# A change to a kernel

A Trainium2 kernel in raw Bass. Each change is traced through the code before it is run; then its result is given, and at the end why.

## The inputs

From the reference program:

~~~python
D_MODEL = 1024
BATCH = 1
SEQ = 512
DEPTH = 2
N_A_LAYERS = DEPTH // 2
N_B_LAYERS = DEPTH - N_A_LAYERS
CONV_KERNEL = 31
HEAD_DIM = 64
N_HEADS = D_MODEL // HEAD_DIM
DILATED_GROUPS = ((128, 1), (512, 4), (2048, 16))
N_DGROUPS = len(DILATED_GROUPS)
GROUP_WIDTH = N_HEADS * HEAD_DIM
BLOCK = 128
ROPE_THETA = 10000.0
N_EXPERT_GROUPS = 4
EXPERTS_PER_GROUP = 4
N_EXPERTS = N_EXPERT_GROUPS * EXPERTS_PER_GROUP
TOP_K_INNER = 2
D_EXPERT = D_MODEL // 2
EPS = 1e-6
kernel_name = "yoco_conformer_dilated_attn_hmoe"
_drawn_inputs = setup_inputs
def setup_inputs(seed: int = 0) -> dict:
    key = jax.random.key(seed)
    ks = jax.random.split(key, 24)
    f32 = jnp.float32
    D = D_MODEL
    def nrm(k, shape, fan_in):
        return jax.random.normal(k, shape, f32) * (fan_in ** -0.5)
    def gain(k, shape):
        return 1.0 + 0.05 * jax.random.normal(k, shape, f32)
    def bias(k, shape):
        return 0.02 * jax.random.normal(k, shape, f32)
    return {
        "x": jax.random.normal(ks[0], (BATCH, SEQ, D), f32),
        "a_norm": gain(ks[1], (N_A_LAYERS, D)),
        "a_w_in": nrm(ks[2], (N_A_LAYERS, D, 2 * D), D),
        "a_b_in": bias(ks[3], (N_A_LAYERS, 2 * D)),
        "a_w_dw": nrm(ks[4], (N_A_LAYERS, CONV_KERNEL, D), CONV_KERNEL),
        "a_b_dw": bias(ks[5], (N_A_LAYERS, D)),
        "a_ln_g": gain(ks[6], (N_A_LAYERS, D)),
        "a_ln_b": bias(ks[7], (N_A_LAYERS, D)),
        "a_w_out": nrm(ks[8], (N_A_LAYERS, D, D), D),
        "a_b_out": bias(ks[9], (N_A_LAYERS, D)),
        "kv_norm": gain(ks[10], (D,)),
        "w_kv": nrm(ks[11], (D, 2 * N_DGROUPS * GROUP_WIDTH), D),
        "b_norm": gain(ks[12], (N_B_LAYERS, D)),
        "b_w_q": nrm(ks[13], (N_B_LAYERS, D, N_DGROUPS * GROUP_WIDTH), D),
        "b_w_o": nrm(ks[14], (N_B_LAYERS, GROUP_WIDTH, D), GROUP_WIDTH),
        "ffn_norm": gain(ks[15], (DEPTH, D)),
        "router_group": nrm(ks[16], (DEPTH, D, N_EXPERT_GROUPS), D),
        "router_expert": nrm(ks[17], (DEPTH, N_EXPERT_GROUPS, D, EXPERTS_PER_GROUP), D),
        "w_gate": nrm(ks[18], (DEPTH, N_EXPERTS, D, D_EXPERT), D),
        "w_up": nrm(ks[19], (DEPTH, N_EXPERTS, D, D_EXPERT), D),
        "w_down": nrm(ks[20], (DEPTH, N_EXPERTS, D_EXPERT, D), D_EXPERT),
        "final_norm": gain(ks[21], (D,)),
    }
def setup_inputs(seed=0):
    import zlib
    import numpy as np
    out = dict(_drawn_inputs(seed))
    spreads = {}
    factors = {'kv_norm': 3.571, 'b_norm': 8.0}
    for name, (base, spread) in spreads.items():
        noise = np.random.default_rng([zlib.crc32(name.encode()), seed]).standard_normal(out[name].shape)
        drawn = base * np.exp(spread * noise) if base else spread * noise
        out[name] = __import__('jax').numpy.asarray(drawn.astype(out[name].dtype))
    for name, factor in factors.items():
        out[name] = (out[name] * factor).astype(out[name].dtype)
    return out
~~~

## The kernel

This version passes the check below. Parts that the changes do not touch are left out, as marked.

~~~python
from contextlib import ExitStack
import concourse.bass as bass
from concourse import mybir
ALU = mybir.AluOpType
ACT = mybir.ActivationFunctionType
AX = mybir.AxisListType.X
F32 = mybir.dt.float32
F32R = mybir.dt.float32r
BF16 = mybir.dt.bfloat16
U16 = mybir.dt.uint16
U32 = mybir.dt.uint32
I32 = mybir.dt.int32
P = 128
D = 1024
T = 512
NT = T // P
KT = D // P
CONV = 31
PAD = CONV - 1
HEAD = 64
NP_HEADS = D // HEAD // 2
NG = 3
E = 16
# ... lines 24 to 28 left out
XB = 8
SLOTS = E + XB
NOWHERE = 8 * T
# ... lines 32 to 41 left out
V_NORM = {"a": 0, "f0": 8, "kv": 16, "q": 24, "f1": 32}
NORM_COLS = 40
PREV, OWN, PHASE, OWN_T, PREV_T, PHASE_T = range(6)
C_BIN, C_BDW, C_LNG, C_LNB, C_ONE, C_TAP, C_WDW = 0, 16, 48, 56, 64, 96, 192
# ... lines 46 to 48 left out
        self.eng, self.sem, self.n, self.base = eng, sem, 0, 0
    def mark(self, ins):
        ins.then_inc(self.sem, 1)
        self.n += 1
    def wait(self, back=0):
        self.eng.wait_ge(self.sem, self.base + self.n - back)
    def step(self, ins):
        self.mark(ins)
        self.wait()
# ... lines 58 to 64 left out
class Count:
    def __init__(self, sem, keys, per):
        self.sem = sem
        self.before = {k: sum(per[:i]) for i, k in enumerate(keys)}
    def at(self, key, n):
        return self.before[key] + n
# ... lines 71 to 80 stand in the diff
        def sem(name):
            return ctx.enter_context(nc.semaphore(name))
        base = (nc.sbuf_base + 63) // 64 * 64
        def at(name, kib, shape, dt=F32):
            return nc.alloc_sbuf_tensor_at(name, shape, dt, offset=base + int(kib * 1024))
        X = at("X", 0, [P, NT, D])
        HT = at("HT", 16, [P, KT, T])
        HTQ = at("HTQ", 32, [P, KT, T])
        WR = at("WR", 48, [P, 6 * 4096])
        WO = at("WO", 144, [P, KT, D])
        SC = at("SC", 176, [P, 7680])
# ... lines 92 to 120 left out
        vT = at("vT", 203.5, [P, T])
# ... lines 122 to 128 stand in the diff
            for d in dims:
                n *= d
            ap = buf[:, at:at + n]
            if len(dims) == 2:
                return ap.rearrange("p (a b) -> p a b", a=dims[0])
            if len(dims) == 3:
                return ap.rearrange("p (a b c) -> p a b c", a=dims[0], b=dims[1])
            if len(dims) == 4:
                return ap.rearrange("p (a b c d) -> p a b c d", a=dims[0], b=dims[1], c=dims[2])
            return ap
# ... lines 139 to 172 left out
        xgT = [cut(SC, 2 * D + b * D, KT, P) for b in range(2)]
        sil = cut(SC, 4096, F)
        hid = cut(SC, 4608, F)
# ... lines 176 to 182 stand in the diff
            n = 1
            for d in dims:
                n *= d
            ap = cut(HTQf, o, *dims)
            o += n
            return ap.bitcast(dt) if dt != F32 else ap
# ... lines 189 to 200 left out
        both = cut(HTQf, o, NT * E // 2).bitcast(BF16).rearrange("p (a b) -> p a b", a=NT)
# ... lines 202 to 208 stand in the diff
        col4 = rs(2 * NT, MAXC)
# ... lines 210 to 220 left out
        last_i = rs(2, dt=I32)
        two_i = rs(2, dt=I32)
# ... lines 223 to 229 stand in the diff
        limits = rs(MAXC + 1)
        xcols = rs(XB)
# ... lines 232 to 262 stand in the diff
        half = KT // 2
        sq_done = Count(sem("sq_done"), norms, [NT] * 5)
        eps_set = sem("eps_set")
        std_ready = Count(sem("std_ready"), norms, [NT] * 5)
        xn_ready = Count(sem("xn_ready"), norms, [NT] * 4 + [0])
# ... lines 268 to 274 stand in the diff
        lead_done = Count(sem("lead_done"), ("w_in", "w_out"), [KT, KT])
# ... lines 276 to 281 left out
        silu_lead, silu_trail = sem("silu_lead"), sem("silu_trail")
# ... lines 283 to 288 stand in the diff
        logit_mm = Count(sem("logit_mm"), L2, [1] * 2)
        gdiff = Count(sem("gdiff"), L2, [1] * 2)
        gexp_done = Count(sem("gexp_done"), L2, [2] * 2)
        both_ready = Count(sem("both_ready"), L2, [1] * 2)
        rank_mm = Count(sem("rank_mm"), L2, [1] * 2)
        routed = Count(sem("routed"), L2, [1] * 2)
        hot_ready = Count(sem("hot_ready"), L2, [1] * 2)
# ... lines 296 to 301 stand in the diff
        wg_in = [[sem(f"wg_in{l}{b}") for b in range(2)] for l in L2]
        wu_in = [[sem(f"wu_in{l}{b}") for b in range(2)] for l in L2]
        wd_in = [[sem(f"wd_in{l}{b}") for b in range(2)] for l in L2]
        gate_mm = [sem(f"gate_mm{l}") for l in L2]
        up_mm = [sem(f"up_mm{l}") for l in L2]
        hT_mm = [sem(f"hT_mm{l}") for l in L2]
        down_mm = [sem(f"down_mm{l}") for l in L2]
        sil_done = [sem(f"sil_done{l}") for l in L2]
        hid_done = [sem(f"hid_done{l}") for l in L2]
        hidT_done = [sem(f"hidT_done{l}") for l in L2]
        y_done = [sem(f"y_done{l}") for l in L2]
# ... lines 313 to 324 stand in the diff
        fin_in, y_ready, out_stored = sem("fin_in"), sem("y_ready"), sem("out_stored")
# ... lines 326 to 331 left out
        def _(sp):
# ... lines 333 to 349 left out
            sp.wait_ge(silu_trail, KT)
# ... lines 351 to 356 stand in the diff
                    sp.wait_ge(wout_mm, 2 * NT)
# ... lines 358 to 366 left out
                last = sp.value_load(last_i[0:1, 0:1], min_val=E // 2 - 1, max_val=(E + XB) // 2 - 1)
                two = sp.value_load(two_i[0:1, 0:1], min_val=0, max_val=1)
# ... lines 369 to 376 left out
                with sp.Fori(1, last) as i:
                    expert_loads(i, (0, 1), 2 * i - 1)
# ... lines 379 to 398 stand in the diff
                for u in range(9):
                    sp.wait_ge(wl_done, 9 * i + (u + 1))
                    unit(a["w_qkv"][bass.ds(9 * i + (u + NU), 1), :, :].rearrange("e p n -> (e p) n"), u % NU)
            for m in range(9 * (NP_HEADS - 1) + NU, 9 * NP_HEADS + KT):
                sp.wait_ge(wl_done, m - NU + 1)
# ... lines 404 to 415 stand in the diff
            sp.wait_ge(out_stored, NT * 16)
        @block.gpsimd
        def _(pool):
# ... lines 419 to 427 left out
            pool.wait_ge(xn_ready.sem, xn_ready.at("a", NT))
            pool.wait_ge(ht_dve.sem, ht_dve.at("a", KT))
            for n in range(NT):
# ... lines 431 to 436 stand in the diff
                for b in range(2):
                    nc.gpsimd.memset(xg[b], 0.0).then_inc(iota_done.sem, 1)
                pool.wait_ge(iota_done.sem, iota_done.at(l, 4))
                def gather(b, n):
                    nc.gpsimd.tensor_copy(scol[b], src_ids[:, bass.ds(2 * n + b, 1)]).then_inc(scol_done[l], 1)
# ... lines 442 to 444 left out
                    nc.gpsimd.tensor_tensor(idle[:, :], ident[:, 0:1], ident[:, 0:1], ALU.mult)
                    pool.indirect_dma_start(xg[b], None, xn_dram[l], bass.IndirectOffsetOnAxis(ap=scol[b], axis=0),
# ... lines 447 to 457 stand in the diff
                pool.wait_ge(routed.sem, routed.at(l, 1))
                last = pool.value_load(last_i[0:1, 0:1], min_val=E // 2 - 1, max_val=(E + XB) // 2 - 1)
                two = pool.value_load(two_i[0:1, 0:1], min_val=0, max_val=1)
                before = pool.value_load(last_i[0:1, 1:2], min_val=E // 2 - 2, max_val=(E + XB) // 2 - 2)
                def stored(n):
                    for b in range(2):
                        pool.wait_ge(y_stored[l][b], n * 16)
                    nc.gpsimd.tensor_tensor(spare[:, 7:8], ident[:, 0:1], ident[:, 0:1], ALU.mult).then_inc(y_free[l], 1)
                def pair(i, more):
                    if not isinstance(i, int):
                        stored(i)
                    for b in range(2):
                        if more:
                            pool.wait_ge(gathered[l][b], (i + 2) * 16)
                            gather(b, i + 2)
                        scatter(b, i)
# ... lines 474 to 479 stand in the diff
                pair(before, False)
                stored(last)
                scatter(0, last)
# ... lines 483 to 497 stand in the diff
                for t in range(6):
                    dst, g = (Qh, t) if t < 3 else (Kh, t - 3)
                    pool.wait_ge(rope_ab_done, 6 * i + (t + 1))
# ... lines 501 to 511 left out
        def _(act):
# ... lines 513 to 516 left out
            act.dma_start(b_out_sb, a["b_out"].to_broadcast([P, D])).then_inc(bout_in, 16)
            act.dma_start(rt.rearrange("p a b -> p (a b)"), a["router"][0]).then_inc(rt_in.sem, 16)
            def norm_act(k):
# ... lines 520 to 525 stand in the diff
                if k == "a":
# ... lines 527 to 546 left out
                if k == "a":
                    leading_in(0)
                    for kt in range(KT):
                        act.wait_ge(xT_ready.sem, xT_ready.at(k, kt + 1))
                        nc.scalar.activation(turned(HTh[:, kt, :]), in_phases(PS[kt][:, :]), ACT.Copy,
                                             scale=vn[:, V_NORM[k] + kt:V_NORM[k] + kt + 1]).then_inc(ht_act.sem, 1)
# ... lines 553 to 628 left out
            for c in range(KT):
                act.wait_ge(ln_n, c + 1)
                nc.scalar.activation(SL[:, c, :].rearrange("p (t s) -> p s t", s=PH), HTQ[:, c, :].rearrange("p (s t) -> p s t", s=PH),
                                     ACT.Silu, bias=cv[:, C_LNB + c:C_LNB + c + 1],
                                     scale=cv[:, C_LNG + c:C_LNG + c + 1]).then_inc(silu_done, 1)
                act.wait_ge(silu_done, c + 1)
                nc.scalar.activation(HTh[:, c, :], SL[:, c, :], ACT.Copy).then_inc(silu_lead, 1)
            def moe_act(l):
# ... lines 637 to 640 left out
                def lead(src, dst, w_in, done, n):
                    act.wait_ge(w_in, n * 16)
                    for q in range(2):
                        kts = slice(q * KT // 2, (q + 1) * KT // 2)
# ... lines 645 to 661 left out
                two = act.value_load(two_i[0:1, 0:1], min_val=0, max_val=1)
                last = act.value_load(last_i[0:1, 0:1], min_val=E // 2 - 1, max_val=(E + XB) // 2 - 1)
                def pair(i, more):
                    def silu_gate(b):
                        act.wait_ge(gate_mm[l], 2 * i + (b + 1))
                        act.wait_ge(hid_done[l], 2 * i + (b + 1))
                        nc.scalar.activation(sil, PS[0][:, :], ACT.Silu).then_inc(sil_done[l], 1)
# ... lines 669 to 676 stand in the diff
                        up_lead(1, i + 1, 2 * i + 1)
                        silu_gate(1)
                        gate_lead(0, i + 2, 2 * i + 2)
                        rows_lead(0, i + 2)
                        up_lead(0, i + 2, 2 * i + 2)
                        store_y(0)
                        rows_lead(1, i + 2)
                        store_y(1)
                    else:
                        with act.If(two > 0):
                            gate_lead(1, i + 1, 2 * i + 1)
                            up_lead(1, i + 1, 2 * i + 1)
                            silu_gate(1)
                        store_y(0)
                        with act.If(two > 0):
                            store_y(1)
# ... lines 693 to 748 left out
        def _(dve):
# ... lines 750 to 755 left out
            def norm_dve(k, update=None):
                if update:
                    update(0)
                for n in range(NT):
                    if update and n + 1 < NT:
                        update(n + 1)
                    one = slice(n, n + 1)
                    dve.wait_ge(std_ready.sem, std_ready.at(k, n + 1))
                    steps.step(V.reciprocal(rstd[:, one], rstd[:, one]))
                    if k == "out":
                        if n == 0:
                            dve.wait_ge(fin_in, 16)
                        V.scalar_tensor_tensor(XN[k][:, n, :], X[:, n, :], rstd[:, one], fin_g, ALU.mult, ALU.mult).then_inc(y_ready, 1)
                    else:
                        V.tensor_scalar(XN[k][:, n, :], X[:, n, :], rstd[:, one], None, ALU.mult).then_inc(xn_ready.sem, 1)
                if k == "out":
                    return
                if k == "kv":
                    trailing(0, 1)
                    for n, (q, kt) in enumerate(KV_ORDER):
                        if n in (6, 10):
                            trailing(n // 4, n // 4 + 1)
                        dst, hi, v = (HQl, HQh, V_NORM["q"]) if q else (HTl, HTh, V_NORM["kv"])
                        dve.wait_ge(ht_act.sem, ht_act.at(k, n + 1))
                        V.scalar_tensor_tensor(dst[:, kt, :], PS[kt][:, :], vn[:, v + kt:v + kt + 1], hi[:, kt, :].bitcast(F32),
                                               ALU.mult, ALU.subtract).then_inc(ht_dve.sem, 1)
                elif k == "a":
                    for kt in range(KT):
                        if kt == 2:
                            trailing_in(0)
                        dve.wait_ge(ht_act.sem, ht_act.at(k, kt + 1))
                        V.scalar_tensor_tensor(turned(HTal[:, kt, :]), in_phases(PS[kt][:, :]), vn[:, V_NORM[k] + kt:V_NORM[k] + kt + 1],
                                               turned(HTh[:, kt, :].bitcast(F32)), ALU.mult, ALU.subtract).then_inc(ht_dve.sem, 1)
                else:
                    for kt in range(1, KT, 2):
                        dve.wait_ge(xT_ready.sem, xT_ready.at(k, kt + 1))
                        V.tensor_scalar(HT[:, kt, :], PS[kt][:, :], vn[:, V_NORM[k] + kt:V_NORM[k] + kt + 1], None, ALU.mult).then_inc(ht_dve.sem, 1)
# ... lines 793 to 798 left out
            def spread(c):
                i, n = BY_BANDS.index(c), PH * LAGS * PH
                if i >= 2:
                    dve.wait_ge(conv_mm, i - 1)
                V.tensor_tensor(band[i % 2][:, :, :, :].rearrange("p q m (r c) -> p (q m r) c", r=PH),
                                cv[:, C_ONE:C_ONE + CB].rearrange("p (o c) -> p o c", o=1).to_broadcast([P, n, CB]),
                                cv[:, C_WDW + i * n:C_WDW + (i + 1) * n].rearrange("p (n o) -> p n o", o=1).to_broadcast([P, n, CB]),
                                ALU.mult)
# ... lines 807 to 893 left out
            for c in range(KT + 2):
                if c < KT:
                    V.tensor_tensor(HTQ[:, c, :], HTQ[:, c, :], lnstd, ALU.mult).then_inc(ln_n, 1)
                if c >= 2:
# ... lines 898 to 900 left out
                    V.tensor_tensor(HTl[:, c - 2, :], SL[:, c - 2, :], HTh[:, c - 2, :].bitcast(F32), ALU.subtract).then_inc(silu_trail, 1)
            def projected(n, mm, k):
                for h in range(2):
                    dve.wait_ge(mm, 2 * n + h + 1)
                    ins = V.tensor_tensor(X[:, n, h * 512:(h + 1) * 512], X[:, n, h * 512:(h + 1) * 512], PS[2 * n + h][:, :], ALU.add)
# ... lines 906 to 916 stand in the diff
                return ap.to_broadcast(list(shape))
            def first_max(values, top1, onehot, scratch):
# ... lines 919 to 923 left out
            def routing(l):
# ... lines 925 to 936 left out
                w4 = what.rearrange("p (k n) s -> p k n s", k=2)
# ... lines 938 to 949 stand in the diff
                V_g = V.tensor_tensor(gexp, lgrp, bc(gmax, P, NT, EG), ALU.subtract)
# ... lines 951 to 969 left out
                def spread(ap, pat, *shape, **kw):
                    return ap.rearrange(pat, **kw).to_broadcast(list(shape))
# ... lines 972 to 987 left out
                steps.step(V.tensor_tensor(col4, col4, inblk, ALU.mult))
                steps.step(V.tensor_reduce(col, col4, AX, ALU.add))
# ... lines 990 to 1007 stand in the diff
                                           spread(eidx, "p (o e) -> p o e", P, XB * (MAXC - 1), E, o=1), ALU.mult))
                steps.step(V.tensor_reduce(blk_f, match.rearrange("p x c e -> p x (c e)"), AX, ALU.add))
# ... lines 1010 to 1028 left out
            def moe_dve(l):
                routing(l)
                two = dve.value_load(two_i[0:1, 0:1], min_val=0, max_val=1)
                last = dve.value_load(last_i[0:1, 0:1], min_val=E // 2 - 1, max_val=(E + XB) // 2 - 1)
                gain = vn[:, V_NORM[f"f{l}"]:V_NORM[f"f{l}"] + KT]
                def trail(raw, hi, lo, lead_done, done, m):
                    for q in range(2):
                        kts = slice(q * KT // 2, (q + 1) * KT // 2)
# ... lines 1037 to 1048 left out
                def rows_trail(b, m):
                    dve.wait_ge(xh_done[l], m + 1)
                    V.tensor_tensor(xgl[b][:, :, :], xgT[b], xgh[b][:, :, :].bitcast(F32), ALU.subtract).then_inc(xl_done[l], 1)
                gate_trail(0, 0)
                for b in range(2):
                    copy_xgT(b, 1)
# ... lines 1055 to 1061 stand in the diff
                        V.tensor_tensor(hid, PS[1][:, :], sil, ALU.mult).then_inc(hid_done[l], 1)
                    def copy_hidT(b):
                        dve.wait_ge(hT_mm[l], 2 * i + (b + 1))
                        if b == 1:
                            dve.wait_ge(down_mm[l], 2 * i + 1)
                        V.tensor_copy(hidT.rearrange("p a b -> p (a b)"), PS[2][:, :]).then_inc(hidT_done[l], 1)
# ... lines 1068 to 1073 stand in the diff
                        gate_trail(0, 2 * i + 2)
                        rows_trail(0, 2 * i + 2)
                        hidden(1)
                        copy_hidT(1)
                        up_trail(0, 2 * i + 2)
                        copy_xgT(1, i + 2)
                        rows_trail(1, 2 * i + 3)
                        dve.wait_ge(down_mm[l], 2 * i + 2)
                    else:
                        with dve.If(two > 0):
                            gate_trail(1, 2 * i + 1)
                        hidden(0)
                        with dve.If(two > 0):
                            up_trail(1, 2 * i + 1)
                        copy_hidT(0)
# ... lines 1089 to 1102 stand in the diff
                steps.enter(i, per)
                for t in range(6):
                    tab = 2 if t < 3 else 0
                    src = PS[t % 2]
                    dve.wait_ge(unit_mm, 9 * i + (t + 1))
# ... lines 1108 to 1152 left out
            for c in range(KT):
                dve.wait_ge(oTh_done, c + 1)
                V.tensor_tensor(HQl[:, c, :], oT[:, c, :], HQh[:, c, :].bitcast(F32), ALU.subtract).then_inc(oTl_done, 1)
# ... lines 1156 to 1165 stand in the diff
            def norm_pe(k):
                if k in ("f0", "f1"):
                    pe.wait_ge(x_upd.sem, x_upd.at(k, NT))
                for n in range(NT):
                    pe.wait_ge(xn_ready.sem, xn_ready.at(k, n + 1))
# ... lines 1171 to 1258 left out
            def moe_pe(l):
# ... lines 1260 to 1268 left out
                for n in range(NT + 1):
                    for m in range(min(n + 1, NT)):
                        ins = M.matmul(PS[1][:, n * E:(n + 1) * E], before_b if m == n else ones_b, both[:, m, :],
                                       start=m == 0, stop=m == min(n, NT - 1))
# ... lines 1273 to 1279 stand in the diff
                two = pe.value_load(two_i[0:1, 0:1], min_val=0, max_val=1)
# ... lines 1281 to 1287 stand in the diff
                    ins.then_inc(xgT_mm[l][b], 1)
# ... lines 1289 to 1299 left out
                def pair(i, more):
# ... lines 1301 to 1311 left out
                    def down(b):
                        pe.wait_ge(wd_in[l][b], (i + 1) * 16)
                        pe.wait_ge(hidT_done[l], 2 * i + (b + 1))
                        pe.wait_ge(y_done[l], 2 * i + (b + 1))
                        for h in range(2):
                            for ft in range(FT):
# ... lines 1318 to 1325 stand in the diff
                        transpose_rows(0, i + 2)
# ... lines 1327 to 1331 left out
                    else:
# ... lines 1333 to 1337 left out
                        down(0)
# ... lines 1339 to 1345 stand in the diff
            norm_pe("kv")
            def prepared(q, kt):
                pe.wait_ge(ht_dve.sem, ht_dve.at("kv", KV_ORDER.index((q, kt)) + 1))
            with pe.Fori(0, NP_HEADS) as i:
# ... lines 1350 to 1353 left out
                for t in range(6):
                    hi, lo, g = (HQh, HQl, t) if t < 3 else (HTh, HTl, t - 3)
                    if t == 3:
                        pe.wait_ge(ht_act.sem, ht_act.at("kv", 2 * KT))
                        pe.wait_ge(ht_dve.sem, ht_dve.at("kv", 2 * KT))
# ... lines 1359 to 1365 left out
                    for kt in range(KT):
# ... lines 1367 to 1369 left out
                        M.matmul(PS[t % 2][:, :], whk, hi[:, kt, :], start=kt == 0, stop=False)
# ... lines 1371 to 1389 stand in the diff
                        ins = M.transpose(PS[2 + g % 2][:, n * P:(n + 1) * P], vT[:, tile_of(g, n)], ident[:, :])
# ... lines 1391 to 1444 left out
                def weigh(h):
                    pe.wait_ge(v_done, 3 * i + 3)
                    O = PS[3 - h]
                    for s, parts in enumerate((
# ... lines 1449 to 1453 left out
                        for g, n, at, w in parts:
                            queries = slice(n * P, n * P + w) if g == 0 else tile_of(g, n)
                            ins = M.matmul(O[:, queries], Vs[:, g, n, h, :], Pm[h][:, s * 512 + at:s * 512 + at + w],
# ... lines 1457 to 1465 stand in the diff
                values(2)
# ... lines 1467 to 1509 left out
    scale = np.float32(HEAD ** -0.5)
# ... lines 1511 to 1536 left out
    kv = f["w_kv"].reshape(P, KT, 2, NG, NP_HEADS, P)
# ... lines 1538 to 1557 left out
~~~

## The check

Each version is built for the chip and then run in the instruction-level simulator with its race detector on. The run must end, and the outputs must be finite and agree with the reference within bounds. A version can fail by a data race, a semaphore race, a deadlock, NaN or inf, wrong values, a read of memory that it has not written, or a refusal by the build. The simulator fills memory that was never written with NaN and refuses most reads of bytes that still belong to an earlier tile.

## Change 1, to the kernel above

~~~diff
--- before.py
+++ after.py
@@ -71,10 +71,9 @@
 def build_program(nc, a):
     x, out = a["x"], a["out"]
     xn_dram = [nc.dram_tensor(f"xn_dram{l}", (T, D), F32).ap() for l in range(2)]
-    y_dram = [nc.dram_tensor(f"y_dram{l}", (2 * T, D), F32).ap() for l in range(2)]
     u_dram = nc.dram_tensor("u_dram", (KT, P, T), F32).ap()
     c_dram = nc.dram_tensor("c_dram", (KT, P, T), F32).ap()
-    x_dram = nc.dram_tensor("x_dram", (T, D), F32).ap()
+    x_dram = [nc.dram_tensor(f"x_dram{l}", (T + P, D), F32).ap() for l in range(2)]
     with ExitStack() as ctx:
         def sb(name, shape, dt=F32):
             return ctx.enter_context(nc.sbuf_tensor(name, shape, dt))
@@ -122,7 +121,7 @@
         PS = [ctx.enter_context(nc.psum_tensor(f"PS{b}", [P, 512], F32)) for b in range(8)]
         c16b = c16[:, :].bitcast(BF16)
         ident_b, before_b, ones_b = c16b[:, 0:P], c16b[:, P:2 * P], c16b[:, 2 * P:3 * P]
-        HTf = HT[:, :, :].rearrange("p a b -> p (a b)")
+        Xf = X[:, :, :].rearrange("p a b -> p (a b)")
         HTQf = HTQ[:, :, :].rearrange("p a b -> p (a b)")
         def cut(buf, at, *dims):
             n = 1
@@ -176,7 +175,6 @@
         hidT = cut(SC, 5120, FT, P)
         yst = [cut(SC, 5632 + b * D, D) for b in range(2)]
         rt = cut(SC, 7680 - KT * (EG + E), KT, EG + E)
-        yg = [cut(HTf, 0, NT, D), cut(SC, 0, NT, D)]
         o = 0
         def rs(*dims, dt=F32):
             nonlocal o
@@ -202,7 +200,8 @@
         o += NT * E // 2
         rank = rs(NT, E)
         count = rs(E)
-        wt = [rs(NT, 1) for _ in range(2)]
+        wt_all = rs(2 * NT)
+        wt = [wt_all[:, k * NT:(k + 1) * NT].rearrange("p (n o) -> p n o", o=1) for k in range(2)]
         rk = rs(2 * NT)
         ge = rs(2 * NT, MAXC + 1)
         inblk = rs(2 * NT, MAXC)
@@ -223,7 +222,7 @@
         parity = rs(4)
         slot_ids = rs(SLOTS, dt=U32)
         src_ids = rs(SLOTS, dt=U32)
-        src_f = rs(SLOTS)
+        gcol = [rs(1) for _ in range(2)]
         scol = [rs(1, dt=U32) for _ in range(2)]
         dcol = [rs(1, dt=U32) for _ in range(2)]
         ones48 = rs(MAXC - 1, E)
@@ -232,31 +231,36 @@
         tie_w = rs(EG)
         eidx = rs(E)
         assert o <= 4096
-        o = 4096
+        o = 0
         def ms(*dims, dt=F32):
             nonlocal o
             n = 1
             for d in dims:
                 n *= d
             w = n * mybir.dt.size(dt) // 4
-            ap = SC[:, o:o + w]
+            ap = Xf[:, o:o + w]
             o += w
             ap = ap.bitcast(dt) if dt != F32 else ap
             names = "abcd"[:len(dims)]
             return ap if len(dims) == 1 else ap.rearrange(f"p ({' '.join(names)}) -> p {' '.join(names)}", **dict(zip(names, dims)))
         seq_i, seq = ms(P, dt=I32), ms(P)
         part_i = ms(2 * NT, dt=I32)
-        what = ms(2 * NT, 4)
+        what = ms(2 * NT, 3)
         rk_hot = ms(2 * NT, P, dt=BF16)
         col_hot = ms(2 * NT, SLOTS)
-        col_what = ms(2 * NT, 4, SLOTS, dt=BF16)
-        found = ms(4, SLOTS)
-        assert o <= 5632
+        col_what = ms(2 * NT, 3, SLOTS, dt=BF16)
+        found = ms(3, SLOTS)
+        token, empty, gates = ms(SLOTS), ms(SLOTS), ms(SLOTS)
+        unused_row = ms(1)
+        wt_rest = ms(2 * NT)
+        wt_parts = ms(2 * NT, 3)
+        col_wt = ms(2 * NT, 3, SLOTS, dt=BF16)
+        assert o <= 4096
         Kh = [KQ[:, h, :, :] for h in range(2)]
         Qh = [KQ[:, 2 + h, :, :] for h in range(2)]
         Pm = [Pm2[:, h * 1920:(h + 1) * 1920] for h in range(2)]
         masks_b = masks[:, :, :].bitcast(BF16)
-        fin_g = cut(WR, 5 * 4096, D)
+        fin_g = cut(WR, 4096, D)
         x_in = [sem(f"x_in{n}") for n in range(NT)]
         const_in, cvec_in, bout_in, wout_in = sem("const_in"), sem("cvec_in"), sem("bout_in"), sem("wout_in")
         norms = ("a", "f0", "kv", "f1", "out")
@@ -268,7 +272,7 @@
         xT_ready = Count(sem("xT_ready"), norms, [KT] * 4 + [0])
         ht_act = Count(sem("ht_act"), norms, [KT, half, 2 * KT, half, 0])
         ht_dve = Count(sem("ht_dve"), norms, [KT, half, 2 * KT, half, 0])
-        x_upd = Count(sem("x_upd"), norms, [0] + [NT] * 4)
+        x_upd = Count(sem("x_upd"), norms, [0, NT, 0, NT, 0])
         v_steps, p_steps = sem("v_steps"), sem("p_steps")
         win_in = [sem(f"win_in{b}") for b in range(2)]
         u_mm, sig_done, glu_done, conv_mm, yph_done = (sem(s) for s in ("u_mm", "sig_done", "glu_done", "conv_mm", "yph_done"))
@@ -283,6 +287,10 @@
         conv_init = sem("conv_init")
         L2 = range(2)
         xn_stored = Count(sem("xn_stored"), L2, [NT * 16] * 2)
+        x_stored = Count(sem("x_stored"), L2, [NT * 16] * 2)
+        wt_hot = Count(sem("wt_hot"), L2, [1] * 2)
+        wt_mm = Count(sem("wt_mm"), L2, [1] * 2)
+        gates_ready = Count(sem("gates_ready"), L2, [1] * 2)
         rt_in = Count(sem("rt_in"), L2, [16] * 2)
         iota_done = Count(sem("iota_done"), L2, [4] * 2)
         src_ready = Count(sem("src_ready"), L2, [1] * 2)
@@ -296,6 +304,7 @@
         slots_mm = Count(sem("slots_mm"), L2, [1] * 2)
         scol_done = [sem(f"scol_done{l}") for l in L2]
         dcol_done = [sem(f"dcol_done{l}") for l in L2]
+        gcol_done = [sem(f"gcol_done{l}") for l in L2]
         gathered = [[sem(f"gathered{l}{b}") for b in range(2)] for l in L2]
         xgT_mm = [[sem(f"xgT_mm{l}{b}") for b in range(2)] for l in L2]
         xgT_done = [[sem(f"xgT_done{l}{b}") for b in range(2)] for l in L2]
@@ -313,12 +322,11 @@
         gh_done, gl_done, uh_done, ul_done, xh_done, xl_done, y_free = (
             [sem(f"{name}{l}") for l in L2] for name in ("gh_done", "gl_done", "uh_done", "ul_done", "xh_done", "xl_done", "y_free"))
         y_stored = [[sem(f"y_stored{l}{b}") for b in range(2)] for l in L2]
-        y_back = [sem(f"y_back{n}") for n in range(NT)]
         att_const, masks_in = sem("att_const"), sem("masks_in")
         wu_raw = [sem(f"wu_raw{s}") for s in range(NU)]
         wh_done, wl_done, unit_mm, att_init = (sem(s) for s in ("wh_done", "wl_done", "unit_mm", "att_init"))
         pairs_done, row_done = sem("pairs_done"), sem("row_done")
-        rope_ab_done, hi_done, oTh_done, oTl_done, x_spilled = (sem(s) for s in ("rope_ab_done", "hi_done", "oTh_done", "oTl_done", "x_spilled"))
+        rope_ab_done, hi_done, oTh_done, oTl_done = (sem(s) for s in ("rope_ab_done", "hi_done", "oTh_done", "oTl_done"))
         rope_done, v_done = (sem(s) for s in ("rope_done", "v_done"))
         s1_mm, max_done, row_mm, vT_done, v_mm = (sem(s) for s in ("s1_mm", "max_done", "row_mm", "vT_done", "v_mm"))
         s2_mm, exp_done, pv_mm, oT_done, wo_mm = (sem(s) for s in ("s2_mm", "exp_done", "pv_mm", "oT_done", "wo_mm"))
@@ -351,6 +359,8 @@
             expert_load(0, 1, 1, wu, "w_up", wu_in)
             def moe_sp(l):
                 for n in range(NT):
+                    sp.wait_ge(x_upd.sem, x_upd.at(f"f{l}", n + 1))
+                    sp.dma_start(x_dram[l][n * P:(n + 1) * P, :], X[:, n, :]).then_inc(x_stored.sem, 16)
                     sp.wait_ge(xn_ready.sem, xn_ready.at(f"f{l}", n + 1))
                     sp.dma_start(xn_dram[l][n * P:(n + 1) * P, :], XN[f"f{l}"][:, n, :]).then_inc(xn_stored.sem, 16)
                 if l == 0:
@@ -379,20 +389,19 @@
                 expert_loads(last, (0,), 2 * before + 1)
                 with sp.If(two > 0):
                     expert_loads(last, (1,), 2 * before + 1)
+                if l == 1:
+                    sp.wait_ge(gate_mm[1], 2 * last + two + 1)
+                    sp.dma_start(fin_g, a["final_norm"].to_broadcast([P, D])).then_inc(fin_in, 16)
                 sp.wait_ge(y_stored[l][0], (last + 1) * 16)
                 sp.wait_ge(y_stored[l][1], seconds)
                 for n in range(NT):
-                    for k in range(2):
-                        sp.dma_start(yg[k][:, n, :], y_dram[l][k * T + n * P:k * T + (n + 1) * P, :]).then_inc(y_back[n], 16)
+                    sp.dma_start(X[:, n, :], x_dram[l][n * P:(n + 1) * P, :]).then_inc(x_in[n], 16)
             moe_sp(0)
             def unit(src, s):
                 sp.dma_start(wraw[:, s, :], src).then_inc(wu_raw[s], 16)
             for m in range(NU):
                 unit(a["w_qkv"][m], m)
             sp.dma_start(rope_t[:, :, :], a["rope"]).then_inc(att_const, 16)
-            for n in range(NT):
-                sp.wait_ge(x_upd.sem, x_upd.at("kv", n + 1))
-                sp.dma_start(x_dram[n * P:(n + 1) * P, :], X[:, n, :]).then_inc(x_spilled, 16)
             sp.wait_ge(xT_ready.sem, xT_ready.at("kv", KT))
             sp.dma_start(masks[:, :, :].rearrange("p a b -> p (a b)"), a["masks"]).then_inc(masks_in, 16)
             with sp.Fori(0, NP_HEADS - 1) as i:
@@ -404,12 +413,11 @@
                 unit(a["w_qkv"][m] if m < 9 * NP_HEADS else a["w_o"][m - 9 * NP_HEADS], m % NU)
             sp.wait_ge(s1_mm, 8 * NP_HEADS)
             for n in range(NT):
-                sp.dma_start(X[:, n, :], x_dram[n * P:(n + 1) * P, :]).then_inc(x_in[n], 16)
+                sp.dma_start(X[:, n, :], x_dram[0][n * P:(n + 1) * P, :]).then_inc(x_in[n], 16)
             sp.wait_ge(oT_done, 2 * NP_HEADS)
             sp.dma_start(rt.rearrange("p a b -> p (a b)"), a["router"][1]).then_inc(rt_in.sem, 16)
             sp.wait_ge(wo_mm, 2 * NT)
             moe_sp(1)
-            sp.dma_start(fin_g, a["final_norm"].to_broadcast([P, D])).then_inc(fin_in, 16)
             for n in range(NT):
                 sp.wait_ge(y_ready, n + 1)
                 sp.dma_start(out[0, n * P:(n + 1) * P, :], XN["out"][:, n, :]).then_inc(out_stored, 16)
@@ -431,6 +439,7 @@
                 nc.gpsimd.tensor_tensor(X[:, n, :], X[:, n, :], b_out_sb, ALU.add).then_inc(bout_added, 1)
             def moe_pool(l):
                 pool.wait_ge(xn_stored.sem, xn_stored.at(l, NT * 16))
+                pool.wait_ge(x_stored.sem, x_stored.at(l, NT * 16))
                 pool.wait_ge(xT_ready.sem, xT_ready.at(f"f{l}", KT))
                 nc.gpsimd.iota(seq_i, pattern=[[1, P]], base=0, channel_multiplier=0).then_inc(iota_done.sem, 1)
                 nc.gpsimd.iota(part_i, pattern=[[0, 2 * NT]], base=0, channel_multiplier=1).then_inc(iota_done.sem, 1)
@@ -447,11 +456,14 @@
                                             bounds_check=T - 1, oob_is_err=False).then_inc(gathered[l][b], 16)
                 def scatter(b, n):
                     nc.gpsimd.tensor_copy(dcol[b], slot_ids[:, bass.ds(2 * n + b, 1)]).then_inc(dcol_done[l], 1)
+                    nc.gpsimd.tensor_copy(gcol[b], gates[:, bass.ds(2 * n + b, 1)]).then_inc(gcol_done[l], 1)
                     pool.wait_ge(y_done[l], 2 * n + (b + 2))
                     pool.wait_ge(dcol_done[l], 2 * n + (b + 1))
+                    if b == 1:
+                        pool.wait_ge(y_stored[l][0], (n + 1) * 16)
                     nc.gpsimd.tensor_tensor(idle[:, :], ident[:, 0:1], ident[:, 0:1], ALU.mult)
-                    pool.indirect_dma_start(y_dram[l], bass.IndirectOffsetOnAxis(ap=dcol[b], axis=0), yst[b], None,
-                                            bounds_check=2 * T - 1, oob_is_err=False).then_inc(y_stored[l][b], 16)
+                    pool.indirect_dma_start(x_dram[l], bass.IndirectOffsetOnAxis(ap=dcol[b], axis=0), yst[b], None,
+                                            bounds_check=T + P - 1, oob_is_err=True, compute_op=ALU.add).then_inc(y_stored[l][b], 16)
                 pool.wait_ge(src_ready.sem, src_ready.at(l, 1))
                 for b in range(2):
                     gather(b, 0)
@@ -474,6 +486,7 @@
                 for b in range(2):
                     pool.wait_ge(gathered[l][b], 16)
                     gather(b, 1)
+                pool.wait_ge(gates_ready.sem, gates_ready.at(l, 1))
                 pair(0, True)
                 with pool.Fori(1, before) as i:
                     pair(i, True)
@@ -483,15 +496,11 @@
                 with pool.If(two > 0):
                     scatter(1, last)
             moe_pool(0)
-            pool.wait_ge(down_mm[0], E)
-            for n in range(NT):
-                pool.wait_ge(y_back[n], 32)
+            pool.wait_ge(xn_ready.sem, xn_ready.at("kv", NT))
             steps.step(nc.gpsimd.memset(Vs[:, :, :, :, :], 1.0))
             steps.step(nc.gpsimd.memset(KQ[HEAD:P, :, :, :], 0.0))
             for h in range(2):
                 steps.step(nc.gpsimd.memset(Kh[h][HEAD:HEAD + 1, :, :], 1.0))
-            pool.wait_ge(x_spilled, NT * 16)
-            pool.wait_ge(xn_ready.sem, xn_ready.at("kv", NT))
             steps.step(nc.gpsimd.memset(QKh[HEAD:P, :, :, :].bitcast(F32), 0.0))
             nc.gpsimd.memset(idle[:, :], 0.0).then_inc(att_init, 1)
             with pool.Fori(0, NP_HEADS) as i:
@@ -520,6 +529,8 @@
                 def square(n):
                     if k == "a":
                         act.wait_ge(x_in[n], 16)
+                    elif k in ("kv", "out"):
+                        act.wait_ge(x_in[n], 32 if k == "kv" else 64)
                     else:
                         act.wait_ge(x_upd.sem, x_upd.at(k, n + 1))
                     nc.scalar.activation(XN[k][:, n, :], X[:, n, :], ACT.Square, accum_out=ss[:, n:n + 1]).then_inc(sq_done.sem, 1)
@@ -669,8 +680,9 @@
                     def store_y(b):
                         act.wait_ge(down_mm[l], 2 * i + (b + 1))
                         act.wait_ge(y_free[l], i + 1)
-                        nc.scalar.activation(yst[b][:, 0:512], PS[3][:, :], ACT.Copy)
-                        nc.scalar.activation(yst[b][:, 512:1024], PS[4][:, :], ACT.Copy).then_inc(y_done[l], 1)
+                        act.wait_ge(gcol_done[l], 2 * i + (b + 1))
+                        nc.scalar.activation(yst[b][:, 0:512], PS[3][:, :], ACT.Copy, scale=gcol[b])
+                        nc.scalar.activation(yst[b][:, 512:1024], PS[4][:, :], ACT.Copy, scale=gcol[b]).then_inc(y_done[l], 1)
                     silu_gate(0)
                     if more:
                         gate_lead(1, i + 1, 2 * i + 1)
@@ -906,11 +918,6 @@
                     steps.mark(ins) if h == 0 else ins.then_inc(x_upd.sem, 1)
                 steps.wait()
                 dve.wait_ge(x_upd.sem, x_upd.at(k, n + 1))
-            def combined(n, l):
-                dve.wait_ge(y_back[n], 32 * (l + 1))
-                steps.step(V.scalar_tensor_tensor(X[:, n, :], yg[0][:, n, :], wt[0][:, n, :], X[:, n, :], ALU.mult, ALU.add))
-                V.scalar_tensor_tensor(X[:, n, :], yg[1][:, n, :], wt[1][:, n, :], X[:, n, :], ALU.mult, ALU.add).then_inc(x_upd.sem, 1)
-                dve.wait_ge(x_upd.sem, x_upd.at(("kv", "out")[l], n + 1))
             dve.wait_ge(bout_added, NT)
             norm_dve("f0", lambda n: projected(n, wout_mm, "f0"))
             def bc(ap, *shape):
@@ -938,12 +945,11 @@
                 steps.mark(V.memset(w4[:, :, :, 0:1], 1.0))
                 for n in range(NT):
                     steps.mark(V.memset(w4[:, :, n, 1:2], float(n)))
-                for k in range(2):
-                    steps.mark(V.memset(w4[:, k, :, 3:4], float(k)))
                 dve.wait_ge(iota_done.sem, iota_done.at(l, 2))
                 steps.mark(V.tensor_copy(seq, seq_i))
                 steps.mark(V.tensor_copy(what[:, :, 2:3], part_i.rearrange("p (k o) -> p k o", o=1)))
                 dve.wait_ge(logit_mm.sem, logit_mm.at(l, 1))
+                steps.mark(V.tensor_scalar(unused_row, what[:, 0, 2:3], float(T), None, ALU.add))
                 steps.step(V.tensor_copy(lg, PS[0][:, 0:NT * (EG + E)].rearrange("p (n e) -> p n e", n=NT)))
                 lgrp, lexp = lg[:, :, 0:EG], lg[:, :, EG:EG + E]
                 first_max(lgrp, gmax, gsel, gsum)
@@ -990,18 +996,17 @@
                 steps.mark(V.tensor_tensor(rk_hot, spread(rk, "p (k o) -> p k o", P, 2 * NT, P, o=1), spread(seq, "p (o j) -> p o j", P, 2 * NT, P, o=1), ALU.is_equal))
                 steps.step(V.tensor_tensor(col_hot, spread(col, "p (k o) -> p k o", P, 2 * NT, SLOTS, o=1),
                                            spread(seq[:, 0:SLOTS], "p (o c) -> p o c", P, 2 * NT, SLOTS, o=1), ALU.is_equal))
-                V.tensor_tensor(col_what, spread(col_hot, "p k (o c) -> p k o c", P, 2 * NT, 4, SLOTS, o=1),
-                                spread(what, "p k (s o) -> p k s o", P, 2 * NT, 4, SLOTS, o=1), ALU.mult).then_inc(hot_ready.sem, 1)
+                V.tensor_tensor(col_what, spread(col_hot, "p k (o c) -> p k o c", P, 2 * NT, 3, SLOTS, o=1),
+                                spread(what, "p k (s o) -> p k s o", P, 2 * NT, 3, SLOTS, o=1), ALU.mult).then_inc(hot_ready.sem, 1)
                 steps.mark(V.tensor_scalar(nover, pos[:, MAXC - 1, E - 1:E], float(E - 1), None, ALU.subtract))
                 steps.step(V.tensor_tensor(match.rearrange("p x c e -> p x (c e)"), spread(pos[:, 1:, :], "p (o c) e -> p o (c e)", P, XB, (MAXC - 1) * E, o=1),
                                            spread(xcols, "p (x o) -> p x o", P, XB, (MAXC - 1) * E, o=1), ALU.is_equal))
                 dve.wait_ge(slots_mm.sem, slots_mm.at(l, 1))
-                steps.step(V.tensor_copy(found, PS[2][:, 0:4 * SLOTS].rearrange("p (s c) -> p s c", s=4)))
-                steps.mark(V.scalar_tensor_tensor(src_f, found[:, 1, :], float(P), found[:, 2, :], ALU.mult, ALU.add))
-                steps.step(V.tensor_scalar(found[:, 0, :], found[:, 0, :], float(-NOWHERE), float(NOWHERE), ALU.mult, ALU.add))
-                steps.step(V.tensor_tensor(src_f, src_f, found[:, 0, :], ALU.add))
-                steps.mark(V.tensor_copy(src_ids, src_f))
-                V.scalar_tensor_tensor(slot_ids, found[:, 3, :], float(T), src_f, ALU.mult, ALU.add).then_inc(src_ready.sem, 1)
+                steps.step(V.tensor_copy(found, PS[2][:, 0:3 * SLOTS].rearrange("p (s c) -> p s c", s=3)))
+                steps.mark(V.scalar_tensor_tensor(token, found[:, 1, :], float(P), found[:, 2, :], ALU.mult, ALU.add))
+                steps.step(V.tensor_scalar(empty, found[:, 0, :], -1.0, 1.0, ALU.mult, ALU.add))
+                steps.mark(V.scalar_tensor_tensor(src_ids, empty, float(NOWHERE), token, ALU.mult, ALU.add))
+                V.scalar_tensor_tensor(slot_ids, empty, unused_row, token, ALU.mult, ALU.add).then_inc(src_ready.sem, 1)
                 steps.step(V.tensor_tensor(match.rearrange("p x c e -> p x (c e)"), match.rearrange("p x c e -> p x (c e)"),
                                            spread(over, "p (o c) e -> p o (c e)", P, XB, (MAXC - 1) * E, o=1), ALU.mult))
                 steps.step(V.tensor_tensor(match.rearrange("p x c e -> p (x c) e"), match.rearrange("p x c e -> p (x c) e"),
@@ -1055,7 +1060,21 @@
                 for b in range(2):
                     rows_trail(b, b)
                 up_trail(0, 0)
+                part = lambda s: wt_parts[:, :, s:s + 1].rearrange("p k o -> p (k o)")
+                bits = wt_rest.bitcast(I32)
+                steps.step(V.tensor_scalar(bits, wt_all.bitcast(I32), -65536, None, ALU.bitwise_and))
+                steps.mark(V.tensor_copy(part(0), wt_rest))
+                steps.step(V.tensor_tensor(part(2), wt_all, wt_rest, ALU.subtract))
+                steps.step(V.tensor_scalar(bits, part(2).bitcast(I32), -65536, None, ALU.bitwise_and))
+                steps.mark(V.tensor_copy(part(1), wt_rest))
+                steps.step(V.tensor_tensor(part(2), part(2), wt_rest, ALU.subtract))
+                V.tensor_tensor(col_wt, col_hot.rearrange("p k (o c) -> p k o c", o=1).to_broadcast([P, 2 * NT, 3, SLOTS]),
+                                wt_parts.rearrange("p k (s o) -> p k s o", o=1).to_broadcast([P, 2 * NT, 3, SLOTS]), ALU.mult).then_inc(wt_hot.sem, 1)
                 def pair(i, more):
+                    def slot_gates():
+                        dve.wait_ge(wt_mm.sem, wt_mm.at(l, 1))
+                        V.tensor_reduce(gates.rearrange("p (c o) -> p c o", o=1), PS[7][:, 0:3 * SLOTS].rearrange("p (s c) -> p c s", s=3),
+                                        AX, ALU.add).then_inc(gates_ready.sem, 1)
                     def hidden(b):
                         dve.wait_ge(sil_done[l], 2 * i + (b + 1))
                         dve.wait_ge(up_mm[l], 2 * i + (b + 1))
@@ -1068,6 +1087,8 @@
                     if more:
                         gate_trail(1, 2 * i + 1)
                         hidden(0)
+                        if isinstance(i, int):
+                            slot_gates()
                         up_trail(1, 2 * i + 1)
                         copy_hidT(0)
                         copy_xgT(0, i + 2)
@@ -1089,14 +1110,15 @@
                         with dve.If(two > 0):
                             hidden(1)
                             copy_hidT(1)
-                with dve.Fori(0, last) as i:
+                pair(0, True)
+                with dve.Fori(1, last) as i:
                     pair(i, True)
                 pair(last, False)
             moe_dve(0)
             def trailing(s, m):
                 dve.wait_ge(wh_done, m)
                 V.tensor_tensor(wl[:, s, :], wraw[:, s, :], wh[:, s, :].bitcast(F32), ALU.subtract).then_inc(wl_done, 1)
-            norm_dve("kv", lambda n: combined(n, 0))
+            norm_dve("kv")
             dve.wait_ge(att_const, 16)
             per = 2 * 5 + 2 * 1 + 2 * 1
             with dve.Fori(0, NP_HEADS) as i:
@@ -1156,10 +1178,10 @@
             for m in range(9 * NP_HEADS + NU, 9 * NP_HEADS + KT):
                 trailing(m % NU, m + 1)
             for n in range(NT):
-                dve.wait_ge(x_in[n], 32)
+                dve.wait_ge(x_in[n], 48)
             norm_dve("f1", lambda n: projected(n, wo_mm, "f1"))
             moe_dve(1)
-            norm_dve("out", lambda n: combined(n, 1))
+            norm_dve("out")
         @block.tensor
         def _(pe):
             M = nc.tensor
@@ -1273,7 +1295,7 @@
                 ins.then_inc(rank_mm.sem, 1)
                 pe.wait_ge(hot_ready.sem, hot_ready.at(l, 1))
                 for k in range(2 * NT):
-                    ins = M.matmul(PS[2][:, 0:4 * SLOTS], rk_hot[:, k, :], col_what[:, k, :, :].rearrange("p s c -> p (s c)"),
+                    ins = M.matmul(PS[2][:, 0:3 * SLOTS], rk_hot[:, k, :], col_what[:, k, :, :].rearrange("p s c -> p (s c)"),
                                    start=k == 0, stop=k == 2 * NT - 1)
                 ins.then_inc(slots_mm.sem, 1)
                 pe.wait_ge(routed.sem, routed.at(l, 1))
@@ -1281,7 +1303,7 @@
                 last = pe.value_load(last_i[0:1, 0:1], min_val=E // 2 - 1, max_val=(E + XB) // 2 - 1)
                 def transpose_rows(b, n):
                     pe.wait_ge(gathered[l][b], n * 16)
-                    if b == 1 or not isinstance(n, int):
+                    if b == 1 or not isinstance(n, int) or n > 1:
                         pe.wait_ge(xgT_done[l][1 - b], n - 1 if b == 0 else n)
                     for kt in range(KT):
                         ins = M.transpose(PS[5 + kt // 4][:, (kt % 4) * P:(kt % 4 + 1) * P], xg[b][:, kt::KT], ident[:, :])
@@ -1318,8 +1340,16 @@
                                 ins = M.matmul(PS[3 + h][:, :], hidT[:, ft, :], wd[b][:, ft, h * 512:(h + 1) * 512],
                                                start=ft == 0, stop=ft == FT - 1)
                         ins.then_inc(down_mm[l], 1)
+                    def slot_gates():
+                        pe.wait_ge(wt_hot.sem, wt_hot.at(l, 1))
+                        for k in range(2 * NT):
+                            ins = M.matmul(PS[7][:, 0:3 * SLOTS], rk_hot[:, k, :], col_wt[:, k, :, :].rearrange("p s c -> p (s c)"),
+                                           start=k == 0, stop=k == 2 * NT - 1)
+                        ins.then_inc(wt_mm.sem, 1)
                     gate(0)
                     up(0)
+                    if isinstance(i, int):
+                        slot_gates()
                     if more:
                         gate(1)
                         transpose_hidden(0)
@@ -1339,7 +1369,8 @@
                         with pe.If(two > 0):
                             transpose_hidden(1)
                             down(1)
-                with pe.Fori(0, last) as i:
+                pair(0, True)
+                with pe.Fori(1, last) as i:
                     pair(i, True)
                 pair(last, False)
             moe_pe(0)
@@ -1371,19 +1402,21 @@
                         M.matmul(PS[t % 2][:, :], whk, lo[:, kt, :], start=False, stop=False)
                         ins = M.matmul(PS[t % 2][:, :], wlk, hi[:, kt, :], start=False, stop=kt == KT - 1)
                     ins.then_inc(unit_mm, 1)
-                def values(g):
-                    pe.wait_ge(wl_done, 9 * i + (7 + g))
+                def values(g, kts=range(KT)):
+                    if kts[0] == 0:
+                        pe.wait_ge(wl_done, 9 * i + (7 + g))
                     if g == 0:
                         pe.wait_ge(pairs_done, i + 1)
                     if g == 2:
                         pe.wait_ge(v_done, 3 * i + 1)
                     dst = PS[2 + g % 2][:, :]
-                    for kt in range(KT):
+                    for kt in kts:
                         whk, wlk = wh[:, g, kt * P:(kt + 1) * P], wl[:, g, kt * P:(kt + 1) * P]
                         M.matmul(dst, whk, HTh[:, kt, :], start=kt == 0, stop=False)
                         M.matmul(dst, whk, HTl[:, kt, :], start=False, stop=False)
                         ins = M.matmul(dst, wlk, HTh[:, kt, :], start=False, stop=kt == KT - 1)
-                    ins.then_inc(unit_mm, 1)
+                    if kts[-1] == KT - 1:
+                        ins.then_inc(unit_mm, 1)
                 def turn(g):
                     pe.wait_ge(vT_done, 3 * i + (g + 1))
                     for n in range(NT):
@@ -1457,9 +1490,10 @@
                                            start=s == 0 and n == 0, stop=s == 3 and n == 3)
                     ins.then_inc(pv_mm, 1)
                 values(0)
+                values(1, range(KT // 2))
                 scores(0)
                 turn(0)
-                values(1)
+                values(1, range(KT // 2, KT))
                 max_rows(0)
                 scores(1)
                 turn(1)
~~~

### Trace

1. The hunks, in order.
   - `y_dram` is dropped. `x_dram` becomes two tensors of (T+P, D) = 640 rows.
   - `HTf` and `yg` give way to `Xf`. `wt_all` joins the two weight columns, `src_f` goes and `gcol` arrives.
   - `ms` moves from SC to X at word 0. `what`, `col_what` and `found` shrink from 4 to 3 parts, and `token`, `empty`, `gates`, `unused_row`, `wt_rest`, `wt_parts` and `col_wt` are added. `fin_g` moves to WR + 4096.
   - `x_upd` counts change. `x_stored`, `wt_hot`, `wt_mm`, `gates_ready` and `gcol_done` are new. `y_back` and `x_spilled` are removed.
   - SP stores X early, loads `fin_g` after `gate_mm[1]`, and reloads X with `x_in`.
   - Pool waits on `x_stored`, copies `gcol`, and scatters with an add into `x_dram`.
   - ACT squares wait on `x_in`, and `store_y` scales by `gcol[b]`.
   - DVE loses `combined`, gains `unused_row`, new slot ids, the weight split and `slot_gates`, and peels pair 0.
   - PE gets 3-part matmuls, `slot_gates` into PS[7], a transpose guard for n > 1, a peeled pair 0 and split `values(1)`.

2. Space in X. With E=16 and XB=8, SLOTS=24. Words:
   - `seq_i` 128, `seq` 128, `part_i` 8 → 264.
   - `what` 24 → 288 and `rk_hot` 512 → 800.
   - `col_hot` 192 → 992 and `col_what` 288 → 1280.
   - `found` 72 → 1352, three of 24 → 1424, `unused_row` 1425.
   - `wt_rest` 8, `wt_parts` 24, `col_wt` 288 → 1745.
   
   The limit is 4096. The total fits, and all of it lies in the rows n=0 and n=1 of X.

3. Who may still read X when `ms` is first written? SP issues `sp.dma_start(x_dram[l][...], X[:, n, :]).then_inc(x_stored.sem, 16)` after `x_upd`. Pool waits `x_stored.at(l, NT * 16)` before its iotas, so words 0–127 and 256–263 are safe. DVE runs `steps.mark(V.memset(w4[:, :, :, 0:1], 1.0))` into words 264–287, inside X[:, 0, :], and its wait on `iota_done` comes after these memsets. `x_stored` is a new name and only Pool waits on it. Pool's first increment after that wait is `iota_done`. Earlier lines of `routing` are left out; being unchanged, they cannot name `x_stored`, and only an earlier `iota_done` wait could help. On the printed lines the memset can overwrite bytes that the n=0 store still reads. The SP queue issuing the DMA proves nothing about its completion.

4. The next DVE lines are `steps.mark(V.tensor_copy(what[:, :, 2:3], part_i...))`, then `dve.wait_ge(logit_mm.sem, ...)`, then the added `steps.mark(V.tensor_scalar(unused_row, what[:, 0, 2:3], float(T), None, ALU.add))`. Is the copy complete when the added line reads it? `mark` only increments; the wait belongs to `step`. `logit_mm` is incremented by PE and does not follow from the copy. The first `steps.step` comes after the read. The VectorE page of the Trainium skill states that the per-op DRAIN does not make a same-engine read-after-write safe without a semaphore or an intervening op. Nothing stands between writer and reader except that unrelated sequencer wait. This pair is unordered for l=0 and l=1, whatever the schedule.

5. New slot ids. `token` is marked, and `empty` is made by `steps.step`, which waits for all marks including `unused_row`. `src_ids` = 4096·empty + token, and an empty slot is skipped by the gather bound T−1. `slot_ids` = token + empty·(512+p), at most 639, which equals `bounds_check=T + P - 1`. The indices are distinct per partition.

6. Accumulating scatters. The DMA page of the Trainium skill says that an accumulate beside another access of the same bytes loses writes unless the earlier semaphore is awaited. `scatter(1, 0)` waits `y_stored[l][0]` ≥ 16. Pair 1 starts with `stored(1)`, both semaphores ≥ 16. `scatter(0, last)` follows `stored(last)`, and `scatter(1, last)` waits (last+1)·16. The initial stores are covered by `x_stored`. Each add has its predecessor complete. Rows 512–639 are never initialised, so adds for empty slots read unwritten DRAM. These rows are never loaded back (reloads stop at row 511); how the simulator treats such a read is a secondary risk.

7. `gcol`. Pool writes `gcol[b]` for n after `scatter(b, n-1)` has waited for the ACT read through `y_done`. ACT waits `gcol_done` ≥ 2i+b+1, the values counted by scatter order b=0, b=1. ACT `store_y(0)` precedes `store_y(1)`, and Pool reaches `scatter(1)` after `y_done` of b=0, so no cycle appears. `scale=gcol[b]` is a legal [P, 1] fp32 operand.

8. Weight split. DVE marks `part(0)`, then the step for `part(2)` waits for both before `bits` is rewritten. The second round has the same form, and the last subtraction is a step before `col_wt`. Three bf16-sized parts per weight times a 0/1 mask keep the value. PE waits `wt_hot`, fills PS[7] columns 0–71 in one group, and DVE reads after `wt_mm`. Printed MoE lines use PS[0]–PS[6], so no bank is shared there. Pool waits `gates_ready` before pair 0, while DVE needs nothing from a scatter first.

9. Reload. SP waits for `y_stored` of both buffers before `x_in`. The counts are 16, 32 after layer 0, 48 after attention, 64 after layer 1, matching the waits 32, 48 and 64. `x_upd` drops to f0 and f1, four each, consistent with `projected`. The `fin_g` load waits for the final gate matmul, and its WR placement is not fully printed.

10. `values(1)` split: kt 0–3 open the PS[3] group and kt 4–7 continue it. `scores(0)` and `turn(0)` lie between, `turn(0)` writing PS[2]. The bank used by `scores` is left out, and the increment stays once per unit.

11. Weighing: the unordered read of `what[:, 0, 2:3]` by the `unused_row` instruction is met in the first routing, and the `what` memset against the X store comes just before it. Both are accesses that no wait orders. The uninitialised spare rows come later. The forecast is that the race detector reports a data race in the routing of layer 0.

Verdict before the run: it fails with a data race (chance of passing: 10 in 100).

### Result

The version failed with a data race.

~~~text
RaceCondition: Single-core race (core 0)
READ(X_49) without proper synchronization with prior op WRITE(X_49) which is DVE instruction #253, but this READ is only synchronized with DVE instructions through #196.
Prior Instruction I-2630 : DVE TensorCopy out=[dt.float32@X_49_set+266:[[4096, 128], [3, 8]]] in=[dt.int32@X_49_set+256:[[4096, 128], [1, 8]]]  update:S[v_steps]++1
Current Instruction I-2632 : DVE TensorScalarPtr wait:S[logit_mm]>=1 out=[dt.float32@X_49_set+1424:[[4096, 128], [1, 1]]] in=[dt.float32@X_49_set+266:[[4096, 128], [1, 1]], 512] op0=AluOpType.add reverse0=False op1=AluOpType.bypass reverse1=False apply_transpose=False is_tensor_scalar_addr=False is_scalar_tensor_tensor=False is_tensor_tensor_scan=False negate_second_output=False  update:S[v_steps]++1
~~~

## Trying a fix

Step 4 found it: I-2632 reads word 266, `what[:, 0, 2:3]`, into `unused_row` at 1424 with only `logit_mm` waited for, while I-2630's copy merely marks `v_steps`. The read needs a completed step before it. Step 3's memset over the X store wants the same: a wait placed before the writes.

~~~diff
--- before.py
+++ after.py
@@ -943,13 +943,13 @@
                 steps.mark(V.memset(ones48, 1.0))
                 w4 = what.rearrange("p (k n) s -> p k n s", k=2)
+                dve.wait_ge(iota_done.sem, iota_done.at(l, 2))
                 steps.mark(V.memset(w4[:, :, :, 0:1], 1.0))
                 for n in range(NT):
                     steps.mark(V.memset(w4[:, :, n, 1:2], float(n)))
-                dve.wait_ge(iota_done.sem, iota_done.at(l, 2))
                 steps.mark(V.tensor_copy(seq, seq_i))
                 steps.mark(V.tensor_copy(what[:, :, 2:3], part_i.rearrange("p (k o) -> p k o", o=1)))
                 dve.wait_ge(logit_mm.sem, logit_mm.at(l, 1))
+                steps.step(V.tensor_copy(lg, PS[0][:, 0:NT * (EG + E)].rearrange("p (n e) -> p n e", n=NT)))
                 steps.mark(V.tensor_scalar(unused_row, what[:, 0, 2:3], float(T), None, ALU.add))
-                steps.step(V.tensor_copy(lg, PS[0][:, 0:NT * (EG + E)].rearrange("p (n e) -> p n e", n=NT)))
                 lgrp, lexp = lg[:, :, 0:EG], lg[:, :, EG:EG + E]
                 first_max(lgrp, gmax, gsel, gsum)
~~~

The step that copies `lg` waits for every earlier mark, the `what` copy included, before `unused_row` is made. The `v_steps` total stays the same, and later steps cover its reader. The moved `iota_done` wait puts the memsets after `x_stored`; only marks stood before it, so a new deadlock is unlikely. What remains is hidden risk: accumulation into the unwritten rows 512 to 639, the `fin_g` placement and the left-out lines. Chance of passing: 72 in 100.

The patched version passed the check.

The run confirms that the moved `lg` step closes the reported race; it was not run on a chip. The moved `iota_done` wait was not tested alone, and the try's "wants the same" is not shown: the failing run passed the memsets without a report. That half guesses at left-out lines of `routing`. It likely adds more order than needed, giving up the memsets' overlap with Pool's `x_stored` wait and iotas.

## Why change 1 failed

The deciding rule is the VectorE page's, which step 4 applies: the per-op DRAIN does not make a read of bytes that an earlier DVE instruction wrote safe, so with nothing else between the two the read needs a wait which implies that write has completed, or an explicit drain. Before the change, the marked copy into `what` had no printed reader until after the `lg` step, whose wait covered all earlier marks. The inserted line read it ahead of that wait.

A chip has the hazard too: a stale word would give a wrong `unused_row`, and so wrong `slot_ids` for empty slots. A long `logit_mm` wait could hide it by timing.

The trace in hindsight. Step 4 decided it, naming both instructions and the missing wait.

Step 11 is not borne out in "Both are accesses that no wait orders". The failing run went past the `what` memsets, which stand earlier on DVE, and reported only the read by `unused_row`. Step 3 had left room for an earlier wait in the left-out opening lines of `routing`; whether one is there is not visible. Its claim that "only an earlier `iota_done` wait could help" is too strong. SP issues each `xn_dram` store after the `x_dram` store of the same n, and within one ring a later packet's write comes after an earlier packet's read, so an earlier wait for `xn_stored` could also order the read of X before the memsets, if both stores use the same rings. The patched version cannot settle this, since it moves the memsets behind `iota_done`.

Step 6 doubted the adds into rows 512–639. The patched version keeps them and passes, so the check accepts them; a chip is not settled. Steps 9 and 10 left the `fin_g` placement and the `scores` bank open, and the patched version, with both unchanged, clears them for the check.

To carry over. When an instruction is inserted among `steps.mark` lines, check that a wait which implies the marked write of each operand has completed lies between that write and the new reader. Here a `steps.step` or `steps.wait` gives it; a wait on another engine's semaphore serves only if its counted increment is ordered after the write, and nothing orders `logit_mm` so.
